# A change to a kernel

A Trainium2 kernel in raw Bass. Each change is traced through the code before it is run; then its result is given, and at the end why.

## The inputs

From the reference program:

~~~python
D_MODEL = 1024
BATCH = 1
SEQ = 1024
DEPTH = 2
DEC_BATCH = 8
DEC_SEQ = 8
PAST_LEN = 2048
PAGE_SIZE = 128
CONV_DIM = D_MODEL // 4
CONV_GROUPS = 4
CONV_W = 3
HG_WIDTH = D_MODEL // 4
HG_HEADS = 4
HG_DK = HG_WIDTH // HG_HEADS
HG_DV = HG_WIDTH // HG_HEADS
HG_CHUNK = 64
ATT_WIDTH = D_MODEL // 2
HEAD_DIM = 64
N_HEADS = ATT_WIDTH // HEAD_DIM
N_KV = 4
KV_WIDTH = N_KV * HEAD_DIM
IDX_HEADS = 8
IDX_DIM = 32
TOPK_MAX = 256
Q_BLOCK = 128
MIX_WIDTH = CONV_DIM + HG_WIDTH + ATT_WIDTH
N_MEM = 256
X_HEADS = 4
X_HEAD_DIM = 128
X_WIDTH = X_HEADS * X_HEAD_DIM
D_FF = 4 * D_MODEL
ROPE_THETA = 10000.0
LN_EPS = 1e-5
DN_ALPHA = (2 * DEPTH) ** 0.25
DN_BETA = (8 * DEPTH) ** -0.25
SPLIT_SIZES = (CONV_DIM, CONV_DIM, CONV_DIM, HG_WIDTH, HG_WIDTH, HG_WIDTH, HG_WIDTH,
               ATT_WIDTH, KV_WIDTH, KV_WIDTH, IDX_HEADS * IDX_DIM, IDX_DIM, IDX_HEADS)
SPLIT_POINTS = tuple(int(s) for s in np.cumsum(SPLIT_SIZES)[:-1])
N_IN = sum(SPLIT_SIZES)
F32 = jnp.float32
~~~

The reference program's inputs, by name, type and shape:

~~~text
x_prompt: float32 [1, 1024, 1024]
x_sample: float32 [8, 8, 1024]
cache_k: float32 [2, 160, 128, 4, 64]
cache_v: float32 [2, 160, 128, 4, 64]
cache_kidx: float32 [2, 160, 128, 32]
state_hgrn: float32 [2, 8, 4, 64, 64]
state_conv: float32 [2, 8, 2, 256]
cache_mem_k: float32 [2, 8, 256, 4, 128]
cache_mem_v: float32 [2, 8, 256, 4, 128]
page_table: int32 [8, 16]
mem_prompt: float32 [1, 256, 1024]
w_in: float32 [2, 1024, 3112]
w_conv: float32 [2, 3, 256]
hg_lb_logits: float32 [2, 256]
hg_norm: float32 [2, 256]
w_out: float32 [2, 1024, 1024]
ln1_g: float32 [2, 1024]
ln1_b: float32 [2, 1024]
w_xq: float32 [2, 1024, 512]
w_xk: float32 [2, 1024, 512]
w_xv: float32 [2, 1024, 512]
w_xo: float32 [2, 512, 1024]
ln2_g: float32 [2, 1024]
ln2_b: float32 [2, 1024]
w_up: float32 [2, 1024, 4096]
w_down: float32 [2, 4096, 1024]
ln3_g: float32 [2, 1024]
ln3_b: float32 [2, 1024]
~~~

## The kernel

This version passes the check below. Parts that the changes do not touch are left out, as marked.

~~~python
from contextlib import ExitStack, contextmanager
import concourse.bass as bass
from concourse import mybir
F32 = mybir.dt.float32
F32R = mybir.dt.float32r
BF16 = mybir.dt.bfloat16
U8 = mybir.dt.uint8
I32 = mybir.dt.int32
ALU = mybir.AluOpType
ACT = mybir.ActivationFunctionType
AX = mybir.AxisListType.X
P = 128
D = 1024
DEPTH = 2
SEQ = 1024
DB, DT = 8, 8
NS = DB * DT
TOK = SEQ + NS
NT = SEQ // P + 1
KC = D // P
# ... lines 21 to 25 left out
IH, ID = 8, 32
NMEM, XH, XD = 256, 4, 128
# ... lines 28 to 35 left out
ALPHA = (2 * DEPTH) ** 0.25
# ... lines 37 to 58 left out
RR = OFF["S"]
class Chain:
    def __init__(self, eng, sem):
        self.eng, self.sem, self.n = eng, sem, 0
# ... lines 63 to 70 left out
def rows(t):
    return P if t < NT - 1 else NS
def build(nc, i, o):
    ctx = ExitStack()
    with ctx:
# ... lines 76 to 80 left out
        par = ctx.enter_context(nc.sbuf_tensor("par", [P, NPAR], F32))
# ... lines 82 to 85 left out
        ps = ctx.enter_context(nc.psum_tensor("ps", [P, 8 * 512], F32))
# ... lines 87 to 90 left out
        def sem(name):
            s = stacks[-1].enter_context(nc.semaphore(name))
            sems.append(s)
            return s
# ... lines 95 to 114 left out
        def bank(n, w=512):
            return ps[:, n * 512:n * 512 + w]
        def tcol(t):
            return slice(t * P, t * P + rows(t))
        ident = cs("ident")
# ... lines 120 to 131 left out
        with nc.Block() as block:
# ... lines 133 to 149 left out
            def _(dve):
# ... lines 151 to 161 left out
                dve.tensor_tensor(stat[:, 8:10], l1, stat[:, 4:6], ALU.subtract).then_inc(s_lb, 1)
# ... lines 163 to 201 left out
        env = dict(nc=nc, i=i, o=o, at=at, cs=cs, bank=bank, tcol=tcol, ps=ps, sem=sem, ident=ident, ident16=ident16,
# ... lines 203 to 221 left out
        with nc.Block() as block:
            @block.sync
            def _(sp):
                X = at("X", 0, NT, D)
                sp.dma_start(o["y_prompt"][0].rearrange("(t p) d -> p t d", p=P), X[:, 0:NT - 1, :]).then_inc(s_yo, 16)
                sp.dma_start(o["y_sample"].rearrange("b t d -> (b t) d"), X[0:NS, NT - 1, :]).then_inc(s_yo, 16)
# ... lines 228 to 237 left out
def topk(e, dve, ch):
    S, M = e["at"]("S", 0, SOFF + SW), e["at"]("M", 0, 2304 + SW)
# ... lines 240 to 309 left out
def index_block(e):
    nc, i, o, at, bank, tcol, sem, layer = (e[k] for k in ("nc", "i", "o", "at", "bank", "tcol", "sem", "layer"))
    ident, w_idx, ps = e["ident"], e["w_idx"], e["ps"]
    X = at("X", 0, NT, D)
# ... lines 314 to 327 left out
    S = at("S", 0, SOFF + SW)
# ... lines 329 to 349 left out
    with nc.Block() as block:
        @block.sync
        def _(sp):
# ... lines 353 to 355 left out
            sp.dma_start(o["y_prompt"][0].rearrange("(t p) d -> p t d", p=P), X[:, 0:NT - 1, :]).then_inc(s_xo, 16)
            sp.dma_start(o["y_sample"].rearrange("b t d -> (b t) d"), X[0:NS, NT - 1, :]).then_inc(s_xo, 16)
# ... lines 358 to 369 left out
        def _(pe):
# ... lines 371 to 381 left out
            def turn(j):
                R = rows(TILES[j])
                pe.wait_ge(s_ro, j + 1)
                if j:
                    pe.wait_ge(s_qk, j)
                for n, src in enumerate((rr[0:R, j % 2, 0:128], rr[0:R, j % 2, 128:256], kr[0:R, j % 2, :])):
                    ins = pe.transpose(bank(5)[:, n * P:n * P + R], src, ident[0:R, 0:R])
                ins.then_inc(s_qp, 1)
# ... lines 390 to 464 left out
        def _(act):
# ... lines 466 to 497 left out
            def summed(m):
# ... lines 499 to 501 left out
                act.copy(S[half, SOFF + 512 * (a % 2):SOFF + 512 * (a % 2) + 512], bank(6)[half, :]).then_inc(s_ss, 1)
            for j, t in enumerate(TILES):
# ... lines 504 to 508 left out
                act.copy(zi[0:R, j % 2, 0:288], bank(4, 296)[0:R, 0:288]).then_inc(s_zi, 1)
                if j:
                    qk(j - 1)
                if j == 1:
                    act.wait_ge(s_wt, 1)
                    act.copy(WS.rearrange("p a s -> p (a s)"), bank(6, 4 * NS)).then_inc(s_ws, 1)
# ... lines 515 to 534 left out
        def _(dve):
# ... lines 536 to 546 left out
            def add(n):
# ... lines 548 to 552 left out
                if t < NT - 1:
                    acc, parts = S[:, off + a:off + b], [(4 * g + h, r[:, n % 2, h * w:(h + 1) * w]) for h in range(4)]
                else:
                    acc = acc_own[0:NS]
                    parts = [(h, r[0:NS, n % 2, h % 4 * w + h // 4 * NS:h % 4 * w + h // 4 * NS + NS]) for h in range(IH)]
# ... lines 558 to 618 left out
SEG = [(0, 384), (384, 768), (768, TOK)]
# ... lines 620 to 625 left out
def mixer_block(e):
    nc, i, o, at, bank, tcol, sem, layer = (e[k] for k in ("nc", "i", "o", "at", "bank", "tcol", "sem", "layer"))
    ident, par, ps = e["ident"], e["par"], e["ps"]
# ... lines 629 to 649 left out
    s_hin, s_oa = sem("hg_state_in"), sem("hg_sample_att_o")
# ... lines 651 to 655 left out
    s_hz, s_ap, s_ad, s_kp, s_ke, s_pp, s_sv, s_op, s_oe = (sem(n) for n in (
# ... lines 657 to 667 left out
    YT = at("A", 0, KC, TOK)
# ... lines 669 to 711 left out
    with nc.Block() as block:
# ... lines 713 to 758 left out
        def _(pe):
# ... lines 760 to 775 left out
            def turn(n, t, chunks):
                R = rows(t)
                pe.wait_ge(s_rot, n + 1)
                if n >= 2:
                    pe.wait_ge(s_re, n - 1)
                for c in range(chunks):
                    ins = pe.transpose(bank(n % 2)[:, c * P:c * P + R], rk[0:R, n % 2, c * P:(c + 1) * P],
                                       ident[0:R, 0:R])
                ins.then_inc(s_rp, 1)
# ... lines 785 to 833 left out
            def tile_out(t):
# ... lines 835 to 846 left out
                for c in range(2):
# ... lines 848 to 855 left out
                    if c:
                        pe.wait_ge(s_oa, 2)
                    for hh in range(2):
                        ins = values(c, hh)
                    ins.then_inc(s_oa, 1)
                    pe.wait_ge(s_oa, 2 * c + 1)
# ... lines 862 to 867 left out
                    if c == 0:
                        ins.then_inc(s_oa, 1)
                ins.then_inc(s_op, 1)
# ... lines 871 to 922 left out
        def _(act):
# ... lines 924 to 926 left out
            def feat():
# ... lines 928 to 932 left out
                p0, x = (f % 2) * 1536, dst[f // 2][:, f % 2, :]
                act.copy(x[:, 0:768].rearrange("p (n s) -> p n s", n=2),
                         ps[:, p0:p0 + 1024].rearrange("p (n s) -> p n s", n=2)[:, :, 0:384])
                act.copy(x[:, 768:TOK], ps[:, p0 + 1024:p0 + 1024 + TOK - 768]).then_inc(s_fe, 1)
            def turned(n, t, chunks):
                act.wait_ge(s_rp, n + 1)
                src = bank(n % 2, chunks * P).rearrange("p (c s) -> p c s", c=chunks)[:, :, 0:rows(t)]
                if chunks == 2:
                    act.copy(kT[:, :, tcol(t)], src).then_inc(s_re, 1)
                else:
                    act.mul(qT[:, :, tcol(t)], src, -(HD ** -0.5)).then_inc(s_re, 1)
            for _ in range(8):
                feat()
            for n in range(2):
                for t in range(NT):
# ... lines 948 to 951 left out
                    if n == 0:
                        act.copy(V[0:R, t, :], bank(6 + u % 2)[0:R, 256:512])
                        act.copy(zk[0:R, u % 2, 0:256], bank(6 + u % 2)[0:R, 0:256]).then_inc(s_ue, 1)
                    else:
                        act.copy(zk[0:R, u % 2, :], bank(6 + u % 2)[0:R, :]).then_inc(s_ue, 1)
# ... lines 957 to 964 left out
            for t in range(NT):
                u, R = 2 * NT + t, rows(t)
                act.wait_ge(s_up, u + 1)
                act.copy(GI[0:R, t, :], bank(6 + u % 2, 256)[0:R, :]).then_inc(s_ue, 1)
# ... lines 969 to 986 left out
            def k_turned(t):
# ... lines 988 to 991 left out
                act.copy(KHT[0:R, t % 2, :], bank(4, 256)[0:R, :]).then_inc(s_ke, 1)
            def o_copied(t):
                R = rows(t)
                act.wait_ge(s_op, t + 1)
# ... lines 996 to 1140 left out
        def _(dve):
# ... lines 1142 to 1175 left out
            def keep_att(t, n):
# ... lines 1177 to 1179 left out
                if n == 0:
# ... lines 1181 to 1184 left out
                    if 6 <= t < NT - 1:
                        dve.wait_ge(s_op, t - 5)
# ... lines 1187 to 1191 left out
            def state(t):
                if t < NT - 1:
# ... lines 1194 to 1196 left out
                    if t >= 1:
                        dve.wait_ge(s_op, t)
# ... lines 1199 to 1207 left out
                dve.wait_ge(s_op, NT)
# ... lines 1209 to 1219 left out
            def unit(t):
# ... lines 1221 to 1259 left out
def attend_block(e):
    nc, i, o, at, bank, tcol, sem, layer = (e[k] for k in ("nc", "i", "o", "at", "bank", "tcol", "sem", "layer"))
    ident, ident16 = e["ident"], e["ident16"]
    qT, kT, V = at("X", 0, 4, TOK), at("X", 4 * TOK, 2, TOK), at("X", 6 * TOK, NT, 256)
    YT = at("A", 0, KC, TOK)
# ... lines 1265 to 1275 left out
    for n, (t, c) in enumerate(units):
        W = (t + 1) * P
# ... lines 1278 to 1287 left out
    parts = [(0, 3), (3, 5), (5, 6), (6, 7), (7, 8)]
# ... lines 1289 to 1308 left out
    with nc.Block() as block:
        @block.sync
        def _(sp):
# ... lines 1312 to 1321 left out
            WO, s_wo = at("W", 0, KC, D), e["s_wo"]
# ... lines 1323 to 1340 left out
        def _(pe):
# ... lines 1342 to 1351 left out
            def turn(q):
                n, tiles = groups[q]
                pe.wait_ge(s_sc, 2 * n + 2)
                if q >= 2:
                    pe.wait_ge(s_ga, q - 1)
                for k, (j, hh) in enumerate(tiles):
                    ins = pe.transpose(bank(4 + q % 2)[:, k * P:(k + 1) * P], Pb[:, buf(n), hh, j * P:(j + 1) * P], ident)
                ins.then_inc(s_tg, 1)
            def values(q):
# ... lines 1361 to 1367 left out
                for k, (j, hh) in enumerate(tiles):
# ... lines 1369 to 1373 left out
            def prompt(p):
# ... lines 1375 to 1378 left out
                for n in range(n0, n1):
                    ahead = of_unit[n + 2] if n + 2 < n1 else []
                    for k, q in enumerate(groups_of[n]):
                        for ci in ahead[k:k + 1]:
                            scores(ci)
                        turn(q)
# ... lines 1385 to 1422 left out
            def sample_turn(bp, g):
# ... lines 1424 to 1428 left out
                for k in range(4 if g < 4 else 1):
                    j = 4 * g + k
                    w = P if j < NPG else NS
                    ins = pe.transpose(bank(4 + m % 2)[0:w, k * P:(k + 1) * P], PS[:, j * P:j * P + w], ident)
# ... lines 1433 to 1447 left out
            def sample_out(bp):
                pe.wait_ge(s_zv, bp + 1)
                pe.transpose(bank(zbank[bp])[:, P:2 * P], YR[:, bp % 2, :], ident).then_inc(s_zw, 1)
            for bp in range(DB // 2):
# ... lines 1452 to 1462 left out
                for g in range(5):
# ... lines 1464 to 1467 left out
                    if g == 1:
                        pe.wait_ge(s_ye, parts[bp][1])
# ... lines 1470 to 1481 left out
        def _(act):
            def exp(n, hh):
                t, c = units[n]
                W = (t + 1) * P
# ... lines 1486 to 1490 left out
            def copy_turned(q):
# ... lines 1492 to 1495 left out
                act.copy(PT[:, q % 4, 0:len(tiles) * P], bank(4 + q % 2, len(tiles) * P)).then_inc(s_ga, 1)
            def copy_out(t):
                act.wait_ge(s_pv, groups_of[4 * t + 3][-1] + 1)
                act.copy(YT[:, 4:8, tcol(t)], bank(6 + t % 2).rearrange("p (c s) -> p c s", c=4)).then_inc(s_ye, 1)
            def prompt(p):
# ... lines 1501 to 1515 left out
                copy_out(parts[p][1] - 1)
            for bp in range(DB // 2):
# ... lines 1518 to 1520 left out
                for g in range(0, 5, 2):
# ... lines 1522 to 1525 left out
                    act.copy(PTS[0:w, 4 * g:4 * g + cnt, :].rearrange("p a b -> p (a b)"),
# ... lines 1527 to 1532 left out
        def _(dve):
# ... lines 1534 to 1558 left out
            def scale(n, hh):
                W = (units[n][0] + 1) * P
# ... lines 1561 to 1590 left out
            def sample_out(bp):
                for k in range(2):
                    part = slice(64 * k, 64 * k + 64)
                    for b2 in range(2):
# ... lines 1595 to 1597 left out
                        ins = dve.tensor_copy(YT[part, 4:8, s0:s0 + DT].rearrange("p (r g) s -> p r g s", r=2),
# ... lines 1599 to 1631 left out
class Norm:
    def __init__(self, e, name, X, lnt):
        self.e, self.X, self.g, self.b = e, X, lnt[:, 0:D], lnt[:, D:2 * D]
        sem = e["sem"]
        self.in_, self.var, self.root, self.unit, self.ready, self.shift = (
# ... lines 1637 to 1640 left out
    def load(self, sp, n, layer):
        sp.dma_start(self.g, lay(self.e["i"]["ln"], layer)[:, n, :].broadcast_to([P, D])).then_inc(self.in_, 16)
        sp.dma_start(self.b, lay(self.e["i"]["ln"], layer)[:, n + 1, :].broadcast_to([P, D])).then_inc(self.in_, 16)
    def stats(self, ch, dve, t):
        R, k = rows(t), t % 2
        for a in range(2):
            ins = dve.bn_stats(self.st[0:R, k, 6 * a:6 * a + 6], self.X[0:R, t, 512 * a:512 * a + 512])
            ch.mark(ins)
        ch.wait()
        mv = self.mv[0:R, 4 * k:4 * k + 4]
        ch(dve.bn_aggr(mv[:, 0:2], self.st[0:R, k, :]))
        dve.tensor_scalar(mv[:, 2:3], mv[:, 1:2], EPS, None, ALU.add).then_inc(self.var, 1)
    def act(self, act, ch, t):
        R, k = rows(t), t % 2
# ... lines 1655 to 1658 left out
    def unit_shift(self, ch, dve, t):
        R, k = rows(t), t % 2
# ... lines 1661 to 1663 left out
        if t >= 2:
            dve.wait_ge(self.unit, t - 1)
# ... lines 1666 to 1669 left out
    def unit_act(self, act, t):
        R, k = rows(t), t % 2
        x = self.X[0:R, t, :]
        act.wait_ge(self.shift, t + 1)
        act.activation(x, x, ACT.Identity, bias=self.rt[0:R, 4 * k + 2:4 * k + 3],
                       scale=self.rt[0:R, 4 * k + 3:4 * k + 4]).then_inc(self.unit, 1)
    def unit_rows(self, ch, dve, t):
        R, k = rows(t), t % 2
        v, r = self.mv[0:R, 4 * k + 2:4 * k + 3], self.rt[0:R, 4 * k + 1:4 * k + 2]
        a, b = self.rt[0:R, 4 * k + 2:4 * k + 3], self.rt[0:R, 4 * k + 3:4 * k + 4]
        dve.wait_ge(self.root, t + 1)
        ch(dve.tensor_scalar(a, r, v, r, ALU.mult, ALU.mult))
        ch(dve.tensor_scalar(a, a, -0.5, 1.5, ALU.mult, ALU.add))
        ch(dve.tensor_scalar(b, r, a, None, ALU.mult))
        x = self.X[0:R, t, :]
        dve.tensor_scalar(x, x, self.mv[0:R, 4 * k:4 * k + 1], b, ALU.subtract, ALU.mult).then_inc(self.unit, 1)
    def pool(self, ch, pool, t):
        R = rows(t)
        x = self.X[0:R, t, :]
        if t == 0:
            pool.wait_ge(self.in_, 32)
# ... lines 1691 to 1696 stand in the diff
    ident, ps = e["ident"], e["ps"]
    X, YT = at("X", 0, NT, D), at("A", 0, KC, TOK)
    WO = at("W", 0, KC, D)
    MT, MKT, WKV = at("W", 0, KC, NMEM), at("W", 0, XH, NMEM), at("W", 2048, KC, 512)
    ln = Norm(e, "ln1", X, at("W", 6144, 2 * D))
    MV, MK = at("W", 8192, 2, 512), at("W", 9216, 2, 512)
# ... lines 1703 to 1708 stand in the diff
    s_mp, s_me, s_mt, s_mte, s_mo = (sem(n) for n in ("mem_done", "mem_copied", "mem_turned", "mem_turn_copied", "mem_out"))
    s_op, s_oa, s_ht, s_he = (sem(n) for n in ("out_done", "out_added", "h_turned", "h_copied"))
    s_wq = e["s_wq"] = sem("w_xq")
    with nc.Block() as block:
        @block.sync
        def _(sp):
            w = lambda n: lay(i[n], layer).rearrange("l (k p) n -> p (l k) n", p=P)
            sp.dma_start(X[:, 0:NT - 1, :], o["y_prompt"][0].rearrange("(t p) d -> p t d", p=P)).then_inc(s_xi[0], 16)
            sp.dma_start(X[0:NS, NT - 1, :], o["y_sample"].rearrange("b t d -> (b t) d")).then_inc(s_xi[1], 16)
            sp.wait_ge(s_wlo, KC)
            ln.load(sp, 0, layer)
            sp.dma_start(MT, i["memT"].rearrange("(k p) m -> p k m", p=P)).then_inc(s_m[0], 16)
            sp.dma_start(WKV, w("w_xk")).then_inc(s_m[1], 16)
            sp.wait_ge(s_mp, 2)
            sp.dma_start(WKV, w("w_xv")).then_inc(s_m[2], 16)
            sp.wait_ge(s_mp, 4)
            sp.dma_start(WKV, w("w_xq")).then_inc(s_wq, 16)
            sp.wait_ge(s_me, 4)
            sp.dma_start(lay(o["mem_k"], layer).rearrange("l b (m p) d -> p (l b m) d", p=P), MK).then_inc(s_mo, 16)
            sp.dma_start(lay(o["mem_v"], layer).rearrange("l b (m p) d -> p (l b m) d", p=P), MV).then_inc(s_mo, 16)
            sp.wait_ge(s_mo, 32)
        @block.tensor
        def _(pe):
            def memory(n):
                if n % 2 == 0:
                    pe.wait_ge(s_m[1 + n // 2], 16)
                if n >= 2:
                    pe.wait_ge(s_me, n - 1)
                for k in range(KC):
                    ins = pe.matmul(bank(6 + n % 2), MT[:, k, (n % 2) * P:(n % 2 + 1) * P], WKV[:, k, :],
                                    start=(k == 0), stop=(k == KC - 1))
                ins.then_inc(s_mp, 1)
            def turn(t):
                R = rows(t)
                pe.wait_ge(ln.ready, t + 1)
                if t:
                    pe.wait_ge(s_he, 2 * t)
                for half in range(2):
                    for c in range(4):
                        k = 4 * half + c
                        ins = pe.transpose(bank(4 + half)[:, c * P:c * P + R], X[0:R, t, k * P:(k + 1) * P],
                                           ident[0:R, 0:R])
                    ins.then_inc(s_ht, 1)
            def product(t, k):
                R = rows(t)
                yh, yl = YH[t % 2][:, k, 0:R], YL[t % 2][:, k, 0:R]
                for p, (y, w) in enumerate(((yh, WH), (yh, WL), (yl, WH))):
                    for a in range(2):
                        ins = pe.matmul(bank(2 * (t % 2) + a)[0:R, :], y, w[:, k, 512 * a:512 * a + 512],
# ... lines 1758 to 1772 stand in the diff
                if t == 4:
                    pe.wait_ge(s_m[0], 16)
# ... lines 1775 to 1786 stand in the diff
            act.preload_act_table_set("natural_log_exp_and_others")
            def memory(n):
                act.wait_ge(s_mp, n + 1)
                act.copy((MK, MV)[n // 2][:, n % 2, :], bank(6 + n % 2)).then_inc(s_me, 1)
            def hcopy(t):
                for half in range(2):
                    act.wait_ge(s_ht, 2 * t + half + 1)
# ... lines 1794 to 1810 stand in the diff
                    mix_high(t + 2)
                ln.act(act, ch, t)
                if t >= 2:
                    hcopy(t - 2)
# ... lines 1815 to 1831 stand in the diff
        def _(dve):
# ... lines 1833 to 1862 stand in the diff
    ident, ps = e["ident"], e["ps"]
    X, HT = at("X", 0, NT, D), at("A", 0, KC, TOK)
    WQ = at("W", 2048, KC, 512)
    MV, MKT = at("W", 8192, 2, 512), at("W", 0, XH, NMEM)
    QX = at(RR, 0, XH, TOK)
    r0 = XH * TOK
    WO = at(RR, r0 + 11776, 4, D)
    QM = at(RR, r0, DB, XH, NS)
    SK = [at(*x, XH, NMEM) for x in ((RR, r0 + 2048), (RR, r0 + 3072), ("W", 9216), ("W", 1024))]
    SV = [at(*x, 2, 512) for x in ((RR, r0 + 4096), (RR, r0 + 5120), ("W", 6144), ("W", 7168))]
    Pb, PT = at(RR, r0 + 6144, 2, XH * NMEM), at(RR, r0 + 8192, 2 * XH, P)
    OT = at(RR, r0 + 9216, XH, P)
    ln = Norm(e, "ln2", X, at(RR, r0 + 9728, 2 * D))
    NM, RS, RI = e["stat"][:, 0:8], e["stat"][:, 8:16], e["stat"][:, 16:24]
    s_wq, s_wo = e["s_wq"], sem("w_xo")
    s_sk, s_sv = [sem(f"mem_keys{n}") for n in range(4)], [sem(f"mem_values{n}") for n in range(4)]
    s_qp, s_qe, s_qm = (sem(n) for n in ("xq_done", "xq_copied", "xq_masked"))
# ... lines 1880 to 1882 left out
    s_gv, s_ge, s_gt, s_gc, s_l8 = (sem(n) for n in (
        "xo_rows_done", "xo_rows_copied", "xo_rows_turned", "xo_picked_dve", "ln2_sample_rows"))
    SV += [x.rearrange("p h m -> p (h m)").rearrange("p (a n) -> p a n", a=2) for x in SK]
    PB8 = at(RR, r0 + 8192, 2, DB, XH * DT)
    OG = Pb[:, 1, :].rearrange("p (g n) -> p g n", g=2)
    def pick(h):
        src = ps[:, 1024:2048].rearrange("p (g h j r q) -> p g h j r q", g=2, h=XH, j=4, r=XH)[:, :, h, :, h, :]
        return OT[:, h, 0:NS].rearrange("p (g j q) -> p g j q", g=2, j=4), src
    with nc.Block() as block:
        @block.sync
        def _(sp):
            sp.dma_start(WO, lay(i["w_xo"], layer).rearrange("l (k p) n -> p (l k) n", p=P)).then_inc(s_wo, 16)
            ln.load(sp, 2, layer)
# ... lines 1896 to 1898 left out
            def values_in(b):
                sp.dma_start(SV[b], lay(i["mem_v"], layer)[:, b].rearrange("l (a p) d -> p (l a) d", p=P)
                             ).then_inc(s_sv[b % 4], 16)
            for b in range(4):
                keys_in(b)
                values_in(b)
            for b in range(4, DB):
                sp.wait_ge(s_sb, b - 3)
                keys_in(b)
            sp.wait_ge(s_sb, DB)
            for b in range(4, DB):
# ... lines 1910 to 1923 stand in the diff
                R = rows(t)
                if t:
                    pe.wait_ge(s_ex, t)
                if t < NT - 1:
                    for h in range(XH):
                        ins = pe.matmul(ps[:, h * NMEM:(h + 1) * NMEM], QX[:, h, tcol(t)], MKT[:, h, :],
                                        start=True, stop=True)
                else:
                    pe.wait_ge(s_qm, 1)
                    for b in range(DB):
                        pe.wait_ge(s_sk[b % 4], 16 * (b // 4 + 1))
                        for h in range(XH):
                            ins = pe.matmul(ps[0:R, h * NMEM:(h + 1) * NMEM], QM[:, b, h, :], SK[b % 4][:, h, :],
# ... lines 1937 to 1940 left out
            def turn(t):
                R = rows(t)
                if t < NT - 1:
                    pe.wait_ge(ln.ready, t + 1)
                else:
                    pe.wait_ge(s_l8, 1)
                for half in range(2):
                    if 2 * t + half >= 1:
                        pe.wait_ge(s_he, 2 * t + half)
                    for c in range(4):
                        k = 4 * half + c
                        ins = pe.transpose(bank(7)[:, c * P:c * P + R], X[0:R, t, k * P:(k + 1) * P], ident[0:R, 0:R])
                    ins.then_inc(s_ht, 1)
            def turn_p(t):
# ... lines 1955 to 1958 left out
                for n in range(8):
                    ins = pe.transpose(bank(2 + n // 4)[:, (n % 4) * P:(n % 4) * P + R],
                                       Pb[0:R, t % 2, n * P:(n + 1) * P], ident[0:R, 0:R])
                ins.then_inc(s_tp, 1)
            def values(t):
# ... lines 1964 to 1966 left out
                if t < NT - 1:
                    for h in range(XH):
# ... lines 1969 to 1972 left out
                else:
# ... lines 1974 to 1984 left out
                    for g in range(2):
                        pe.wait_ge(s_ge, g + 1)
                        for h in range(XH):
                            ins = pe.transpose(bank(2 + g)[:, h * P:(h + 1) * P], OG[:, g, h * P:(h + 1) * P], ident)
                    ins.then_inc(s_gt, 1)
            def project(t):
# ... lines 1991 to 2000 left out
                for k in range(XH):
                    for a in range(2):
                        ins = pe.matmul(bank(5 + a)[0:R, :], OT[:, k, 0:R], WO[:, k, 512 * a:512 * a + 512],
                                        start=(k == 0), stop=(k == XH - 1))
                ins.then_inc(s_xp, 1)
            scores(0)
            for t in range(NT + 3):
                if t + 1 < NT:
                    scores(t + 1)
                if t < NT:
                    turn_p(t)
                if 1 <= t <= NT:
                    project(t - 1)
                if t < NT:
                    values(t)
                if t >= 3:
                    turn(t - 3)
        @block.scalar
        def _(act):
            ch = chains(e, act, "act")
# ... lines 2021 to 2030 stand in the diff
                if t >= 2:
                    act.wait_ge(s_tp, t - 1)
                for h in range(XH):
                    ins = act.activation(Pb[0:R, k, h * NMEM:(h + 1) * NMEM], ps[0:R, h * NMEM:(h + 1) * NMEM],
                                         ACT.Exp, bias=NM[0:R, 4 * k + h:4 * k + h + 1],
                                         accum_out=RS[0:R, 4 * k + h:4 * k + h + 1])
                ins.then_inc(s_ex, 1)
            def hcopy(t):
                for half in range(2):
                    act.wait_ge(s_ht, 2 * t + half + 1)
                    act.copy(HT[:, 4 * half:4 * half + 4, tcol(t)],
                             bank(7).rearrange("p (c s) -> p c s", c=4)[:, :, 0:rows(t)]).then_inc(s_he, 1)
            exp(0)
            for t in range(NT + 3):
                if t < NT:
# ... lines 2046 to 2051 left out
                    if t < NT - 1:
                        act.copy(PT, ps[:, 1024:2048].rearrange("p (n s) -> p n s", n=8)).then_inc(s_te, 1)
                    else:
                        for a in range(2):
                            act.copy(PB8[:, a].rearrange("p b (h q) -> p h b q", h=XH),
                                     ps[:, 1024:2048].rearrange("p (h a b q) -> p h a b q", h=XH, a=2, q=DT
                                                                )[:, :, a, 0:DB, :]).then_inc(s_te, 1)
                    if t < NT - 1:
# ... lines 2060 to 2062 left out
                        act.copy(OT[:, :, 0:R], bank(4).rearrange("p (h s) -> p h s", h=XH)[:, :, 0:R]
                                 ).then_inc(s_pe, 1)
                    else:
                        for g in range(2):
                            act.wait_ge(s_gv, g + 1)
                            act.copy(OG[:, g, :], bank(g)).then_inc(s_ge, 1)
                        act.wait_ge(s_xp, t)
                        act.wait_ge(s_gt, 1)
                        for h in range(2):
                            act.copy(*pick(h)).then_inc(s_pe, 1)
                if 2 <= t < NT + 2:
                    ln.act(act, ch, t - 2)
# ... lines 2075 to 2078 left out
        def _(pool):
            ch = chains(e, pool, "pool")
            ch(pool.memset(at(RR, r0, DB * XH * NS), 0.0))
            pool.wait_ge(s_qe, XH)
            for b in range(DB):
                c = slice(b * DT, (b + 1) * DT)
                ch.mark(pool.tensor_copy(QM[:, b, :, c], QX[:, :, SEQ + b * DT:SEQ + (b + 1) * DT]))
            ch.wait()
            pool.engine_nop().then_inc(s_qm, 1)
            for t in range(NT - 1):
                ln.pool(ch, pool, t)
            keep(e, ch, "pool")
        @block.vector
        def _(dve):
            ch = chains(e, dve, "dve")
            def rowmax(t):
# ... lines 2095 to 2101 left out
                dve.tensor_reduce(NM[0:R, 4 * k:4 * k + 4], ps[0:R, 0:1024].rearrange("p (h m) -> p h m", h=XH), AX,
                                  ALU.max, negate=True).then_inc(s_mx, 1)
            def scale(t):
# ... lines 2105 to 2107 left out
                p = Pb[0:R, k, :].rearrange("p (h m) -> p h m", h=XH)
                dve.tensor_tensor(p, p, RI[0:R, 4 * k:4 * k + 4].unsqueeze(2).broadcast_to([R, XH, NMEM]),
# ... lines 2110 to 2112 left out
            for t in range(NT + 2):
# ... lines 2114 to 2116 left out
                if t == NT:
                    ln.unit_rows(ch, dve, t - 2)
                    dve.wait_ge(s_gt, 1)
                    for h in range(2, XH):
                        dve.tensor_copy(*pick(h)).then_inc(s_gc, 1)
                if 1 <= t <= NT:
                    R = rows(t - 1)
                    dve.wait_ge(s_xp, t)
                    dve.scalar_tensor_tensor(X[0:R, t - 1, :], X[0:R, t - 1, :], ALPHA, ps[0:R, 2560:3584],
                                             ALU.mult, ALU.add).then_inc(s_xa, 1)
                    dve.wait_ge(s_xa, t)
                    ln.stats(ch, dve, t - 1)
                if t >= 2 and t != NT:
                    ln.unit_rows(ch, dve, t - 2)
            x = X[0:NS, NT - 1, :]
            dve.wait_ge(ln.in_, 32)
            dve.wait_ge(ln.unit, NT)
            ch(dve.tensor_tensor(x, x, ln.g[0:NS], ALU.mult))
            dve.tensor_tensor(x, x, ln.b[0:NS], ALU.add).then_inc(s_l8, 1)
# ... lines 2136 to 2139 left out
FFN_PARTS = 2 * (KC * TOK + FFC * TOK + FFC * D + KC * P)
LN3_POOL = [0, 1, 2, 3, 4, 6]
def ffn_block(e):
    nc, i, o, at, bank, tcol, sem, layer = (e[k] for k in ("nc", "i", "o", "at", "bank", "tcol", "sem", "layer"))
    ps = e["ps"]
    X, HT = at("X", 0, NT, D), at("A", 0, KC, TOK)
    WU = [at(NHEAD, 0, KC, FFC * P), at("A", 0, KC, FFC * P)]
    WD = at("A", 2048, FFC, D)
    SQ = [at("A", 4096, TOK), at(NHEAD, 2048, TOK)]
    ln = Norm(e, "ln3", X, at("A", 4096 + TOK, 2 * D))
    parts, n = [], 0
    for c, w in ((KC, TOK), (FFC, TOK), (FFC, D), (KC, P)):
        parts.append([e["parts"][:, n + k * c * w:n + (k + 1) * c * w].rearrange("p (a b) -> p a b", a=c)
                      for k in range(2)])
        n += 2 * c * w
    (HH, HL), _, (DH, DL), (WH, WL) = parts
    UU = e["parts"][:, 2 * KC * TOK:2 * KC * TOK + 2 * FFC * TOK].rearrange("p (a b) -> p a b", a=FFC)
# ... lines 2157 to 2164 left out
    with nc.Block() as block:
        @block.sync
        def _(sp):
# ... lines 2168 to 2176 left out
            ln.load(sp, 4, layer)
# ... lines 2178 to 2189 left out
        def _(pe):
            with pe.Fori(0, FFG // 2) as g2:
                for n in range(2):
                    for c in range(FFC):
                        if c == 0:
                            pe.wait_ge(s_ad, g2 * (2 * NT) + (n * NT + AD0 - 1))
                        for half in range(2):
# ... lines 2197 to 2199 left out
                            for k in range(4 * half, 4 * half + 4):
                                for w, h in ((WH, HH), (WH, HL), (WL, HH)):
                                    for b, (x, y) in enumerate(SEG):
# ... lines 2203 to 2234 left out
        def _(act):
            ch = chains(e, act, "act")
            for k in range(KC - 2):
                act.copy(HH[:, k, :], HT[:, k, :]).then_inc(s_th, 1)
            with act.Fori(0, FFG // 2) as g2:
                for n in range(2):
                    def up_high(c, half):
                        act.wait_ge(s_ub, g2 * (4 * FFC) + (2 * (FFC * n + c) + half - 1 + UB0))
                        ks = slice(4 * half, 4 * half + 4)
                        act.copy(WH[:, ks, :], WU[n][:, ks, c * P:(c + 1) * P]).then_inc(s_hi, 1)
                    def down_high(c):
                        act.copy(DH[:, c, :], WD[:, c, :]).then_inc(s_dhi, 1)
# ... lines 2247 to 2255 left out
                    for c in range(FFC):
                        def square_high(b):
                            x, y = SEG[b]
                            act.wait_ge(s_sq, g2 * (6 * FFC) + (3 * (FFC * n + c) + b + 1))
                            act.copy(UH[:, c, x:y], SQ[c][:, x:y]).then_inc(s_qh, 1)
                        act.wait_ge(s_ub, g2 * (4 * FFC) + (2 * (FFC * n + c) + 2 + UB0))
                        for b, (x, y) in enumerate(SEG):
# ... lines 2263 to 2267 left out
            for t in range(NT + 1):
                if t < NT:
                    ln.act(act, ch, t)
                if t:
                    ln.unit_act(act, t - 1)
            keep(e, ch, "act")
        @block.gpsimd
        def _(pool):
            ch = chains(e, pool, "pool")
            for k in range(KC - 2, KC):
                pool.tensor_copy(HH[:, k, :], HT[:, k, :]).then_inc(s_tp, 1)
            with pool.Fori(0, FFG // 2) as g2:
                for n in range(2):
                    def up_low(c, half):
                        pool.wait_ge(s_hi, g2 * (4 * FFC) + (2 * (FFC * n + c) + half + 1))
                        ks = slice(4 * half, 4 * half + 4)
                        pool.tensor_tensor(WL[:, ks, :], WU[n][:, ks, c * P:(c + 1) * P], WH[:, ks, :], ALU.subtract
                                           ).then_inc(s_uh, 1)
                    def down_low(c):
                        pool.wait_ge(s_dhi, g2 * (2 * FFC) + (FFC * n + c + 1))
                        pool.tensor_tensor(DL[:, c, :], WD[:, c, :], DH[:, c, :], ALU.subtract).then_inc(s_dl, 1)
# ... lines 2289 to 2294 left out
            for t in LN3_POOL:
                ln.pool(ch, pool, t)
            keep(e, ch, "pool")
        @block.vector
        def _(dve):
# ... lines 2300 to 2303 left out
            for k in range(KC):
# ... lines 2305 to 2308 left out
                dve.tensor_tensor(HL[:, k, :], HT[:, k, :], HH[:, k, :], ALU.subtract).then_inc(s_tl, 1)
            for t in range(NT):
                R = rows(t)
                ch.mark(dve.tensor_scalar(X[0:R, t, :], X[0:R, t, :], ALPHA, None, ALU.mult))
            ch.mark(dve.memset(X[NS:P, NT - 1, :], 0.0))
            ch.wait()
            def group(g2, n, last):
                dve.wait_ge(s_ad, g2 * (2 * NT) + (n * NT + AD0))
                for c in range(FFC):
                    def low(b):
                        x, y = SEG[b]
                        dve.wait_ge(s_qh, g2 * (6 * FFC) + (3 * (FFC * n + c) + b + 1))
                        z = min(y, SEQ)
                        dve.tensor_tensor(ULP[:, c, x:z], SQ[c][:, x:z], UH[:, c, x:z], ALU.subtract
                                          ).then_inc(s_ql, 1)
                        if y == TOK:
                            dve.tensor_tensor(ULS[:, c, :], SQ[c][:, SEQ:TOK], UHS[:, c, :], ALU.subtract
                                              ).then_inc(s_ql, 1)
                    for b, (x, y) in enumerate(SEG):
# ... lines 2328 to 2333 left out
                for t in range(NT):
                    dve.wait_ge(s_dn, g2 * (2 * NT) + (n * NT + t + 1 + DN0))
                    b0 = (6, 0)[t % 2] * 512
                    dve.tensor_tensor(X[:, t, :], X[:, t, :], ps[:, b0:b0 + 1024], ALU.add).then_inc(s_ad, 1)
                    if last:
                        dve.wait_ge(s_ad, (FFG - 1) * NT + t + 1 + AD0)
                        if t == NT - 1:
                            fold = SQ[0][0:NS, 0:D]
                            ch(dve.tensor_copy(fold, X[NS:P, t, :]))
                            ch(dve.tensor_tensor(X[0:NS, t, :], X[0:NS, t, :], fold, ALU.add))
                        ln.stats(ch, dve, t)
                        if t:
                            ln.unit_shift(ch, dve, t - 1)
# ... lines 2347 to 2351 left out
            ln.unit_shift(ch, dve, NT - 1)
            for t in range(NT):
                if t not in LN3_POOL:
                    ln.pool(ch, dve, t)
            keep(e, ch, "dve")
def constants():
# ... lines 2358 to 2363 left out
    put("ident", np.eye(P, dtype=f4))
# ... lines 2365 to 2392 left out
    for n, s in enumerate(LEVELS):
# ... lines 2394 to 2396 left out
_OUTS = [("y_prompt", (1, SEQ, D)), ("y_sample", (DB, DT, D)),
# ... lines 2398 to 2433 left out
    ins = {k: nc.dram_tensor("in_" + k, v.shape, mybir.dt.from_np(v.dtype), kind="ExternalInput").ap()
           for k, v in arrays.items()}
# ... lines 2436 to 2446 left out
~~~

## The check

Each version is built for the chip and then run in the instruction-level simulator with its race detector on. The run must end, and the outputs must be finite and agree with the reference within bounds. A version can fail by a data race, a semaphore race, a deadlock, NaN or inf, wrong values, a read of memory that it has not written, or a refusal by the build. The simulator fills memory that was never written with NaN and refuses most reads of bytes that still belong to an earlier tile.

## Change 1, to the kernel above

~~~diff
--- before.py
+++ after.py
@@ -1691,6 +1691,7 @@
         pool.wait_ge(self.unit, t + 1)
         ch(pool.tensor_tensor(x, x, self.g[0:R], ALU.mult))
         pool.tensor_tensor(x, x, self.b[0:R], ALU.add).then_inc(self.ready, 1)
+XQB = [(2, 3, 0), (5, 6, 7)]
 OUT_PARTS = 2 * KC * D + 4 * KC * P
 def out_block(e):
     nc, i, o, at, bank, tcol, sem, layer = (e[k] for k in ("nc", "i", "o", "at", "bank", "tcol", "sem", "layer"))
@@ -1703,6 +1704,9 @@
     part = lambda n, w: e["parts"][:, n:n + KC * w].rearrange("p (a b) -> p a b", a=KC)
     WH, WL = part(0, D), part(KC * D, D)
     YH, YL = ([part(2 * KC * D + (2 * n + b) * KC * P, P) for b in range(2)] for n in range(2))
+    YH0, YL0 = (e["parts"][:, 2 * KC * D + 2 * n * KC * P:2 * KC * D + (2 * n + 2) * KC * P] for n in range(2))
+    def first_two(y, k):
+        return y.rearrange("p (b a s) -> p b a s", b=2, a=KC)[:, :, k, :]
     s_wh, s_wlo, s_yh, s_yl = sem("w_out_high"), sem("w_out_low"), sem("mix_high"), sem("mix_low")
     s_m = [sem(f"mem_in{n}") for n in range(3)]
     s_wo, s_xi = e["s_wo"], [sem(f"x_back{n}") for n in range(2)]
@@ -1758,15 +1762,20 @@
                                         start=(k == 0 and p == 0), stop=(k == KC - 1 and p == 2))
                 if k == KC - 1:
                     ins.then_inc(s_op, 1)
-            for k in range(KC):
+            for k in range(KC // 2):
+                pe.wait_ge(s_yl, k + 1)
                 pe.wait_ge(s_wlo, k + 1)
                 for t in range(2):
-                    if k == 0:
-                        pe.wait_ge(s_yl, t + 1)
+                    product(t, k)
+            for t in range(2):
+                for k in range(KC // 2, KC):
+                    if t == 0:
+                        pe.wait_ge(s_yl, k + 1)
+                        pe.wait_ge(s_wlo, k + 1)
                     product(t, k)
             for t in range(2, NT):
                 pe.wait_ge(s_oa, t - 1)
-                pe.wait_ge(s_yl, t + 1)
+                pe.wait_ge(s_yl, KC + t - 1)
                 for k in range(KC):
                     product(t, k)
                 turn(t - 2)
@@ -1775,12 +1784,17 @@
                 if t in (4, 6):
                     memory(t - 4)
                     memory(t - 3)
-            turn(NT - 2)
-            turn(NT - 1)
             for m in range(2):
                 for h in range(XH):
-                    ins = pe.transpose(bank(m)[:, h * P:(h + 1) * P], MK[:, m, h * P:(h + 1) * P], ident)
+                    ins = pe.transpose(bank(6 + m)[:, h * P:(h + 1) * P], MK[:, m, h * P:(h + 1) * P], ident)
                 ins.then_inc(s_mt, 1)
+            turn(NT - 2)
+            pe.wait_ge(s_wq, 16)
+            pe.wait_ge(s_oa, NT - 1)
+            for k in range(KC):
+                for n, (a, b) in enumerate(SEG[0:2]):
+                    pe.matmul(bank(XQB[0][n], b - a), WKV[:, k, 0:P], YT[:, k, a:b], start=(k == 0), stop=(k == KC - 1))
+            turn(NT - 1)
         @block.scalar
         def _(act):
             ch = chains(e, act, "act")
@@ -1794,17 +1808,16 @@
                     act.copy(YT[:, 4 * half:4 * half + 4, tcol(t)],
                              bank(4 + half).rearrange("p (c s) -> p c s", c=4)[:, :, 0:rows(t)]).then_inc(s_he, 1)
             def mix_high(t):
-                if t >= 2:
-                    act.wait_ge(s_op, t - 1)
+                act.wait_ge(s_op, t - 1)
                 act.copy(YH[t % 2][:, :, 0:rows(t)], YT[:, :, tcol(t)]).then_inc(s_yh, 1)
+            def first_high(k):
+                act.copy(first_two(YH0, k), YT[:, k, 0:2 * P].rearrange("p (b s) -> p b s", b=2)).then_inc(s_yh, 1)
             def weights_high(k):
                 if k % 4 == 0:
                     act.wait_ge(s_wo[k // 4], layer * (16, 64)[k // 4] + (16, 64)[k // 4])
                 act.copy(WH[:, k, :], WO[:, k, :]).then_inc(s_wh, 1)
-            mix_high(0)
-            weights_high(0)
-            mix_high(1)
-            for k in range(1, KC):
+            for k in range(KC):
+                first_high(k)
                 weights_high(k)
             for t in range(NT):
                 if t + 2 < NT:
@@ -1815,17 +1828,17 @@
                 if t in (4, 6):
                     memory(t - 4)
                     memory(t - 3)
+            for m in range(2):
+                act.wait_ge(s_mt, m + 1)
+                act.copy(MKT[:, :, m * P:(m + 1) * P], bank(6 + m).rearrange("p (h s) -> p h s", h=XH)
+                         ).then_inc(s_mte, 1)
             hcopy(NT - 2)
             hcopy(NT - 1)
-            for m in range(2):
-                act.wait_ge(s_mt, m + 1)
-                act.copy(MKT[:, :, m * P:(m + 1) * P], bank(m).rearrange("p (h s) -> p h s", h=XH)
-                         ).then_inc(s_mte, 1)
             keep(e, ch, "act")
         @block.gpsimd
         def _(pool):
             ch = chains(e, pool, "pool")
-            for t in range(NT):
+            for t in range(NT - 1):
                 ln.pool(ch, pool, t)
             keep(e, ch, "pool")
         @block.vector
@@ -1833,30 +1846,29 @@
             ch = chains(e, dve, "dve")
             ch.mark(dve.tensor_scalar(e["kvrow"][:, :], e["kvrow"][:, :], float(NPHYS * P), None, ALU.add))
             def mix_low(t):
-                dve.wait_ge(s_yh, t + 1)
+                dve.wait_ge(s_yh, KC + t - 1)
                 dve.tensor_tensor(YL[t % 2][:, :, 0:rows(t)], YT[:, :, tcol(t)], YH[t % 2][:, :, 0:rows(t)],
                                   ALU.subtract).then_inc(s_yl, 1)
-            mix_low(0)
             for k in range(KC):
+                dve.wait_ge(s_yh, k + 1)
+                dve.tensor_tensor(first_two(YL0, k), YT[:, k, 0:2 * P].rearrange("p (b s) -> p b s", b=2),
+                                  first_two(YH0, k), ALU.subtract).then_inc(s_yl, 1)
                 dve.wait_ge(s_wh, k + 1)
                 dve.tensor_tensor(WL[:, k, :], WO[:, k, :], WH[:, k, :], ALU.subtract).then_inc(s_wlo, 1)
-                if k == 0:
-                    mix_low(1)
             dve.wait_ge(s_xi[0], 16)
             dve.wait_ge(s_xi[1], 16)
-            for t in range(NT + 1):
-                if t < NT:
-                    R = rows(t)
-                    if 1 <= t < NT - 1:
-                        mix_low(t + 1)
-                    dve.wait_ge(s_op, t + 1)
-                    ins = dve.scalar_tensor_tensor(X[0:R, t, :], X[0:R, t, :], ALPHA,
-                                                   ps[0:R, 1024 * (t % 2):1024 * (t % 2) + 1024], ALU.mult, ALU.add)
-                    ins.then_inc(s_oa, 1)
-                    dve.wait_ge(s_oa, t + 1)
-                    ln.stats(ch, dve, t)
-                if t:
-                    ln.unit_rows(ch, dve, t - 1)
+            for t in range(NT):
+                R = rows(t)
+                dve.wait_ge(s_op, t + 1)
+                dve.scalar_tensor_tensor(X[0:R, t, :], X[0:R, t, :], ALPHA,
+                                         ps[0:R, 1024 * (t % 2):1024 * (t % 2) + 1024], ALU.mult, ALU.add
+                                         ).then_inc(s_oa, 1)
+                dve.wait_ge(s_oa, t + 1)
+                ln.stats(ch, dve, t)
+                if t + 2 < NT:
+                    mix_low(t + 2)
+                ln.unit_rows(ch, dve, t)
+            ln.pool(ch, dve, NT - 1)
             keep(e, ch, "dve")
 def cross_block(e):
     nc, i, o, at, bank, tcol, sem, layer = (e[k] for k in ("nc", "i", "o", "at", "bank", "tcol", "sem", "layer"))
@@ -1910,14 +1922,14 @@
                 values_in(b)
         @block.tensor
         def _(pe):
-            pe.wait_ge(s_wq, 16)
             for c in range(XH):
                 if c >= 2:
                     pe.wait_ge(s_qe, c - 1)
                 for k in range(KC):
                     for n, (a, b) in enumerate(SEG):
-                        ins = pe.matmul(bank(3 * (c % 2) + n, b - a), WQ[:, k, c * P:(c + 1) * P], HT[:, k, a:b],
-                                        start=(k == 0), stop=(k == KC - 1))
+                        if c or n == 2:
+                            ins = pe.matmul(bank(XQB[c % 2][n], b - a), WQ[:, k, c * P:(c + 1) * P], HT[:, k, a:b],
+                                            start=(k == 0), stop=(k == KC - 1))
                 ins.then_inc(s_qp, 1)
             pe.wait_ge(s_qe, XH)
             def scores(t):
@@ -2021,10 +2033,10 @@
             act.preload_act_table_set("natural_log_exp_and_others")
             for c in range(XH):
                 act.wait_ge(s_qp, c + 1)
-                p0 = (c % 2) * 1536
+                p0 = 512 * XQB[c % 2][0]
                 act.mul(QX[:, c, 0:768].rearrange("p (n s) -> p n s", n=2),
                         ps[:, p0:p0 + 1024].rearrange("p (n s) -> p n s", n=2)[:, :, 0:384], XD ** -0.5)
-                act.mul(QX[:, c, 768:TOK], ps[:, p0 + 1024:p0 + 1024 + TOK - 768], XD ** -0.5).then_inc(s_qe, 1)
+                act.mul(QX[:, c, 768:TOK], bank(XQB[c % 2][2], TOK - 768), XD ** -0.5).then_inc(s_qe, 1)
             def exp(t):
                 R, k = rows(t), t % 2
                 act.wait_ge(s_mx, t + 1)
~~~

### Trace

1. The diff, in order.
 - Adds `XQB = [(2, 3, 0), (5, 6, 7)]`, a PSUM bank table.
 - Adds views `YH0`, `YL0` and `first_two` over the same parts bytes as `YH` and `YL`.
 - PE start of out_block: k-halves for tiles 0 and 1; new counts on `s_yl`.
 - PE tail: MK transposes move to banks 6 and 7, before `turn(NT - 2)`; two query segments go to banks 2 and 3 between `turn(NT - 2)` and `turn(NT - 1)`.
 - ACT: `first_high(k)` eight times on `s_yh`; `MKT` copies move ahead of the last two `hcopy`.
 - Pool: the norm loop stops at `NT - 1`.
 - DVE: per-k lows, a re-ordered tile loop, and `ln.pool(ch, dve, NT - 1)`.
 - cross_block: the `s_wq` wait is gone; query banks follow `XQB`; ACT reads follow.

2. New views. `YH[b]` starts at `2*KC*D + b*KC*P`, and `YL[b]` at `2*KC*D + (2+b)*KC*P`. `YH0` covers b = 0, 1 from `2*KC*D`, and `YL0` the next 2·KC·P. `first_two` gives [P, 2, 128] for one k, matching `YT[:, k, 0:2 * P]` split by b. Shapes and bytes agree, and the engines (ACT copy, DVE subtract in SBUF) are legal.

3. Counts on `s_yh` and `s_yl`. ACT gives 1..8 from `first_high(0..7)`, then `mix_high(2)` gives 9 and `mix_high(8)` gives 15. `mix_low(t)` waits `KC + t - 1`: 9 at t=2, 15 at t=8. DVE's `s_yl` runs likewise, and PE waits `KC + t - 1`. For k in 0..3 PE waits `s_yl` and `s_wlo` at k+1; for k in 4..7 it does so at t=0 only, and t=1 follows on the same queue. All counts close.

4. Reuse of `YH` and `YL`. `mix_high(2)` waits `s_op >= 1`, the end of product(0, 7), so YH[0] is free. `mix_low(t + 2)` comes after DVE's own `wait_ge(s_op, t + 1)`, so YL[t % 2] is free. The split first halves keep accumulation in banks 0,1 and 2,3, each bank with one group: `start` at k=0, p=0 and `stop` at the last. No second group opens in a bank.

5. Can the loop deadlock? At t=2 PE needs `s_oa >= 1` and `s_yl >= 9`. DVE reaches mix_low(2) after stats(0), and ACT's mix_high(2) needs only s_op 1. unit_rows(0) needs root 1, from `ln.act` right after mix_high(2). A middle trip, t=5: product(5) needs s_oa 4 and s_yl 12, both from DVE trip 3, and ACT's hcopy(3) at trip 5 needs turn(3) after product(5). At the end mix_low(8) runs in DVE trip 6 and ACT's mix_high(8) in ACT trip 6. No cycle.

6. MK transposes into banks 6 and 7. Are ACT's reads of memory(2) and memory(3) finished? The preceding turn(6) waits `s_he >= 12`, which is hcopy(5) in ACT trip 7, later on ACT's queue than the copies of trip 6. The Trainium skill's PSUM page calls ScalarE's queue strict FIFO, and increments attached to an engine instruction fire on completion. The MK rows were copied at trip 4, earlier still. `MKT` overlays MT, whose last reader is memory(3) on PE, before `s_mt`. This closes.

7. Early query product. `WKV` holds w_xq after `pe.wait_ge(s_wq, 16)`; that load waits only `s_mp >= 4`, reached at PE trip 6. Banks 2 and 3 were last used by product(7), read by DVE, and `s_oa >= 8` covers that. Columns 0..767 are tiles 0..5, and turn(7) waits `s_he >= 14`, so hcopy(0..6) is done. `WKV[:, k, 0:P]` is the slice of c=0 in `WQ`, at the same address. Each k visits the two banks, each with its own group. This closes.

8. cross_block. For c=0 only segment n=2 is made, in bank 0; ACT reads 1024:2048 (banks 2, 3) and bank 0. For c=1: banks 5, 6 and 7, with p0 = 2560. For c=2 the wait `s_qe >= 1` frees 2, 3, 0. scores start after `s_qe >= XH`. The removed `s_wq` wait now stands earlier on the same queue.

9. The norm's last tile on DVE. `ln.pool` waits `self.in_` only for t == 0, so does DVE read `g` and `b` unordered with their DMAs? DVE has waited `s_op >= 9`; product(8) follows turn(5) on PE, which waited `ln.ready >= 6`, and Pool gave that after its `in_` wait. The DMA is ordered before, so this closes.

10. Who increments `ln.ready` now? Pool tiles 0..7 give eight increments through `.then_inc(self.ready, 1)`, and DVE gives one for tile 8 with the same line. Is DVE's held until Pool's eighth? Before its two operations DVE waits `self.unit >= 9`, which its own unit_rows(8) supplies. Its other waits reach Pool only through PE's turn(5), that is, ready 6. No line of DVE waits for Pool tile 6 or 7.

11. Readers: `turn(t)` waits `pe.wait_ge(ln.ready, t + 1)`. turn(7) waits for 8. Pool tiles 0..6 make 7, and DVE's tile 8 makes 8, while Pool's tile 7 may still be multiplying. The same holds for turn(6) at 7: six Pool tiles plus DVE's. product(8) sets s_op 9 before turn(6), so DVE's increment is not held behind either wait: PE's turn(6) and turn(7) come after s_op 9 and nothing makes DVE wait for them. The wait can therefore be met by different increments, and in one of those cases PE transposes `X[:, 7, :]` while Pool writes it.

12. Does some other line order Pool before it? turn(8) at 9 needs all nine and is sound. The waits of turn(6) and turn(7) have no second condition on Pool; `s_he` comes from ACT and tells only of earlier tiles. In cross_block the sample rows carry `s_l8` for this reason; out_block has no such split. The suspicion stands.

13. Weighing. Buffers, banks, counts and cycles close. The fault is the shared `ln.ready`: DVE's increment for tile 8 is unordered with Pool's for tiles 6 and 7 and with PE's waits for 7 and 8. That ambiguity is in the ordering itself and holds on every schedule, whereas the overlap on X depends on speeds. The forecast is a semaphore race, reported on `ln.ready`, ahead of any data race on X.

Verdict before the run: it fails with a semaphore race (chance of passing: 6 in 100).

### Result

The version failed with a semaphore race.

~~~text
SemaphoreRace: DVE (I-9513) increments semaphore 213:ln1_ready from 8 to 9 and is not ordered after PE (I-9089)'s wait for it >= 7, which can be met by Pool (I-9301) (incremented it to 7) and also by this update: on hardware the wait may pass after either.
~~~

## Why change 1 failed

Another version passed the same check. Against the failing version:

~~~diff
--- before.py
+++ after.py
@@ -1707,6 +1707,7 @@
     YH0, YL0 = (e["parts"][:, 2 * KC * D + 2 * n * KC * P:2 * KC * D + (2 * n + 2) * KC * P] for n in range(2))
     def first_two(y, k):
         return y.rearrange("p (b a s) -> p b a s", b=2, a=KC)[:, :, k, :]
+    s_l8 = sem("ln1_sample_rows")
     s_wh, s_wlo, s_yh, s_yl = sem("w_out_high"), sem("w_out_low"), sem("mix_high"), sem("mix_low")
     s_m = [sem(f"mem_in{n}") for n in range(3)]
     s_wo, s_xi = e["s_wo"], [sem(f"x_back{n}") for n in range(2)]
@@ -1744,7 +1745,10 @@
                 ins.then_inc(s_mp, 1)
             def turn(t):
                 R = rows(t)
-                pe.wait_ge(ln.ready, t + 1)
+                if t < NT - 1:
+                    pe.wait_ge(ln.ready, t + 1)
+                else:
+                    pe.wait_ge(s_l8, 1)
                 if t:
                     pe.wait_ge(s_he, 2 * t)
                 for half in range(2):
@@ -1868,7 +1872,11 @@
                 if t + 2 < NT:
                     mix_low(t + 2)
                 ln.unit_rows(ch, dve, t)
-            ln.pool(ch, dve, NT - 1)
+            x = X[0:NS, NT - 1, :]
+            dve.wait_ge(ln.in_, 32)
+            dve.wait_ge(ln.unit, NT)
+            ch(dve.tensor_tensor(x, x, ln.g[0:NS], ALU.mult))
+            dve.tensor_tensor(x, x, ln.b[0:NS], ALU.add).then_inc(s_l8, 1)
             keep(e, ch, "dve")
 def cross_block(e):
     nc, i, o, at, bank, tcol, sem, layer = (e[k] for k in ("nc", "i", "o", "at", "bank", "tcol", "sem", "layer"))
~~~

`ln.pool(ch, dve, NT - 1)` ends in `.then_inc(self.ready, 1)` on DVE, while Pool's `for t in range(NT - 1)` loop gives eight increments of the same semaphore. PE's `pe.wait_ge(ln.ready, t + 1)` asks for 7 at turn(6). Pool's seventh increment meets it, but so could six of Pool's plus DVE's. Before its increment DVE waits for `self.unit` at 9, its own count, for `self.root` at 9 in `unit_rows`, and for s_op 9, which PE signals in product(8) before turn(6); no wait places it after turn(6)'s wait or after Pool's seventh increment. In the simulated order it came last, 8 to 9, and the checker still objects to the missing order, as the message states. The message gives one half of the rule: order after the increments that the wait counted would also have been enough.

The repair's `s_l8` takes DVE's increment off `ln.ready`. turn(0) to turn(7) then count Pool alone, and `pe.wait_ge(s_l8, 1)` serves turn(8). That cures it; it does not silence the check. The explicit `dve.wait_ge(ln.in_, 32)` also states the load wait directly.

On a chip, were DVE's increment to come early, PE could transpose rows of `X` that Pool had not yet scaled and shifted. The architecture page says engines run in parallel and synchronise only through semaphores, so the harm is possible; it is not run.

The trace in hindsight. Steps 10 and 11 decided it: two engines raise `ln.ready`, and turn(6)'s wait for 7 does not tell them apart. The message names that wait and DVE's update.

Step 13 speaks of "PE's waits for 7 and 8": the message names only the wait for >= 7, and on the code the wait for 8 at turn(7) is exposed in the same way. Step 5 leans on the body of `Norm.act`, which is partly left out.

The passing version settles, for the simulator, the doubts about counts, banks and the early query product closed in steps 3 to 8; it does not test step 9, because it adds the explicit wait on `ln.in_`.

To carry over. When one iteration of a loop moves to another engine but still increments the shared counting semaphore, check each earlier threshold wait: the moved increment must be ordered after it, or after the increments that it counts, or use its own semaphore.
